# A change to a kernel

A Trainium2 kernel in Tile. Each change is traced through the code before it is run; then its result is given, and at the end why.

## The inputs

From the reference program:

~~~python
D_MODEL = 1024
BATCH = 1
SEQ = 256
DEPTH = 2
GRID_W = 64
CTX_LEN = 256
N_MOD = 9
FFN_HIDDEN = 2816
NORM_EPS = 1e-6
ROPE_BASE = 10000.0
MLA_HEADS = 8
QK_NOPE = 64
QK_ROPE = 32
V_DIM = 64
Q_RANK = 384
KV_RANK = 256
Q_BLOCK = 128
S5_CH = 512
S5_GROUP = 16
S5_GROUPS = S5_CH // S5_GROUP
S5_STATE = 64
S5_MIN_STEP = 1e-3
S5_MAX_STEP = 1e-1
HY_CH = 512
HY_BANDS = 16
HY_EMB = 1 + 2 * HY_BANDS
HY_FILT_HIDDEN = 64
HY_SHORT = 3
HY_DECAY_TARGET = 1e-2
HY_MIN_DECAY = math.log(HY_DECAY_TARGET) / 1.5
HY_MAX_DECAY = math.log(HY_DECAY_TARGET) / 0.3
LRU_CH = 512
LRU_BLOCKS = 8
LRU_BLOCK = LRU_CH // LRU_BLOCKS
LRU_CONV = 4
LRU_C = 8.0
EVEN_IN = Q_RANK + KV_RANK + QK_ROPE + S5_CH
EVEN_MIX = MLA_HEADS * V_DIM + S5_CH
ODD_IN = 3 * HY_CH + 2 * LRU_CH
ODD_MIX = HY_CH + LRU_CH
N_EVEN = (DEPTH + 1) // 2
N_ODD = DEPTH // 2
kernel_name = 'hybrid_mla_s5_hyena_rglru_diffusion_trunk'
~~~

The reference program's inputs, by name, type and shape:

~~~text
x: float32 [1, 256, 1024]
c: float32 [1, 1024]
ctx: float32 [1, 256, 1024]
c_ctx: float32 [1024]
mod_w: float32 [2, 1024, 9216]
mod_b: float32 [2, 9216]
norm_ffn1: float32 [2, 1024]
norm_mix: float32 [2, 1024]
norm_ffn2: float32 [2, 1024]
ffn1_w_gate: float32 [2, 1024, 2816]
ffn1_w_up: float32 [2, 1024, 2816]
ffn1_w_down: float32 [2, 2816, 1024]
ffn2_w_gate: float32 [2, 1024, 2816]
ffn2_w_up: float32 [2, 1024, 2816]
ffn2_w_down: float32 [2, 2816, 1024]
ev_w_in: float32 [1, 1024, 1184]
mla_q_norm: float32 [1, 384]
mla_w_uq: float32 [1, 384, 768]
mla_kv_norm: float32 [1, 256]
mla_w_ukv: float32 [1, 256, 1024]
s5_lambda_re: float32 [1, 2, 32, 64]
s5_lambda_im: float32 [1, 2, 32, 64]
s5_log_step: float32 [1, 2, 32]
s5_b_re: float32 [1, 2, 32, 64, 16]
s5_b_im: float32 [1, 2, 32, 64, 16]
s5_c_re: float32 [1, 2, 32, 16, 64]
s5_c_im: float32 [1, 2, 32, 16, 64]
s5_d: float32 [1, 512]
s5_w_glu: float32 [1, 512, 512]
s5_b_glu: float32 [1, 512]
ev_w_out: float32 [1, 1024, 1024]
od_w_in: float32 [1, 1024, 2560]
hy_conv_w: float32 [1, 3, 1536]
hy_conv_b: float32 [1, 1536]
hy_filt_w1: float32 [1, 33, 64]
hy_filt_b1: float32 [1, 64]
hy_filt_w2: float32 [1, 64, 64]
hy_filt_b2: float32 [1, 64]
hy_filt_w3: float32 [1, 64, 1024]
hy_sin_freq: float32 [1, 2, 64]
hy_bias: float32 [1, 512]
lru_conv_w: float32 [1, 4, 512]
lru_conv_b: float32 [1, 512]
lru_w_a: float32 [1, 2, 8, 64, 64]
lru_b_a: float32 [1, 2, 512]
lru_w_x: float32 [1, 2, 8, 64, 64]
lru_b_x: float32 [1, 2, 512]
lru_lambda: float32 [1, 2, 512]
od_w_out: float32 [1, 1024, 1024]
final_norm: float32 [1024]
~~~

## The kernel

This version passes the check below. Parts that the changes do not touch are left out, as marked.

~~~python
import math
from contextlib import ExitStack
import numpy as np
import concourse.bass as bass
import concourse.tile as tile
from concourse import mybir
F32 = mybir.dt.float32
F32R = mybir.dt.float32r
I32 = mybir.dt.int32
AF = mybir.ActivationFunctionType
ALU = mybir.AluOpType
AX = mybir.AxisListType
PSUM = bass.MemoryType.PSUM
DRAM = bass.MemoryType.DRAM
P = 128
D = 1024
KT = D // P
NTOK = 256
T2 = 2 * NTOK
F = 2816
NF = F // P
CHUNKS = ((0, 6), (6, 14), (14, 22))
EPS = 1e-6
H = 8
HN, HR, HV = 64, 32, 64
QKD = HN + HR
GRID_W = 64
ROPE_BASE = 10000.0
L = 8
SOON = 100
NCH = T2 // L
NG = 32
NPASS = 8
EVEN, ODD = (7, 8, 4), (12, 13, 14)
GPP = 4
HYC = 512
BANDS = 16
MIN_DECAY = math.log(1e-2) / 1.5
MAX_DECAY = math.log(1e-2) / 0.3
LRU_C = 8.0
TWO_PI = 2.0 * math.pi
MAGIC = 12582912.0
CTX, LAT = (0, NTOK), (NTOK, T2)
VEC = {CTX: 1, LAT: 0}
def _split3(value, b1, b2):
    def cut(v, bits):
        m, e = math.frexp(v)
        return math.ldexp(math.floor(m * (1 << bits)), e - bits)
    p1 = cut(value, b1)
    p2 = cut(value - p1, b2)
    return p1, p2, float(np.float32(value - p1 - p2))
PI_PARTS = _split3(TWO_PI, 9, 11)
LN_PARTS = _split3(math.log(2.0), 9, 11)
class Builder:
    def __init__(self, tc, ctx, t, out):
        self.tc, self.nc, self.t, self.out = tc, tc.nc, t, out
        pool = lambda name, bufs, **kw: ctx.enter_context(tc.tile_pool(name=name, bufs=bufs, **kw))
        self.cst = pool("cst", 1)
        self.rawp = pool("rawp", 4)
        self.wp = pool("wp", 4)
        self.sm = pool("sm", 4)
        self.pmm = pool("pmm", 6, space=PSUM)
        self.psm = pool("psm", 2, space=PSUM)
        self.dram = pool("dram", 1, space=DRAM)
        for p, k in ((self.cst, 8), (self.sm, 8)):
            p.tile([P, k], F32, tag="pad", name=f"pad{k}")
        self.n = 0
        self.bg = []
        self.stage = None
        self.last_act = None
        self.done = None
        self.keep = tc.keep_in_program_order
    def uid(self, s):
        self.n += 1
        return f"{s}_{self.n}"
    def phase(self, **tags):
        if self.stage is not None:
            self.stage.close()
        self.stage, self.pools = ExitStack(), {}
        for tag, bufs in tags.items():
            p = self.stage.enter_context(self.tc.tile_pool(name=self.uid(tag), bufs=bufs, reuse_waits="tile"))
            self.pools[tag] = p
    def slot(self, tag, shape, dt=F32):
        return self.pools[tag].tile(shape, dt, tag=tag, name=self.uid(tag))
    def small(self, shape, tag, dt=F32, bufs=4):
        return self.sm.tile(shape, dt, tag=tag, name=self.uid(tag), bufs=bufs)
    def const(self, shape, name, src=None, dt=F32):
        tl = self.cst.tile(shape, dt, tag=name, name=name)
        if src is not None:
            self.nc.sync.dma_start(tl, src)
        return tl
    def pm(self):
        return self.pmm.tile([P, T2], F32, tag="mm", name=self.uid("mm"))
    def ps(self):
        return self.psm.tile([P, T2], F32, tag="ps", name=self.uid("ps"))
    def start(self, gen, rate):
        self.bg.append([gen, rate, 0.0])
    def tick(self, n=1):
        for job in list(self.bg):
            job[2] += n * job[1]
            while job[2] >= 1.0:
                job[2] -= 1.0
                try:
                    next(job[0])
                except StopIteration:
                    self.bg.remove(job)
                    break
    def drain(self):
        while self.bg:
            self.tick()
    def need(self, l, m):
        while (l, m) not in self.mod:
            self.tick()
        return self.mod[l, m]
    def wload(self, src, n, tag=None):
        nc = self.nc
        raw = self.rawp.tile([P, 1024], F32, tag="raw", name=self.uid("raw"))
        nc.sync.dma_start(raw[:, :n], src)
        if tag is None:
            w = self.wp.tile([P, 2, 1024], F32R, tag="w", name=self.uid("w"))
            hi, lo = w[:, 0], w[:, 1]
        else:
            hi, lo = (self.slot(tag, [P, 1024], F32R) for _ in range(2))
        nc.scalar.copy(hi[:, :n], raw[:, :n])
        nc.vector.tensor_sub(lo[:, :n], raw[:, :n], hi[:, :n])
        return hi, lo
    def mm3(self, ps, w, x, first=True, last=True, keep=False):
        mm = self.nc.tensor.matmul
        if keep:
            mm = lambda *a, **k: self.keep(self.nc.tensor.matmul(*a, **k))
        n = len(w)
        for i, ((wh, wl), (xh, xl)) in enumerate(zip(w, x)):
            mm(ps, lhsT=wh, rhs=xh, start=first and i == 0, stop=False)
            mm(ps, lhsT=wh, rhs=xl, start=False, stop=False)
            r = mm(ps, lhsT=wl, rhs=xh, start=False, stop=last and i == n - 1)
        return r
    def split(self, hi, lo, src):
        self.nc.scalar.copy(hi, src)
        self.nc.vector.tensor_sub(lo, src, hi)
    def mod_fix(self, l, m, raw, src, i0, i1):
        nc = self.nc
        n = i1 - i0
        c = src.shape[-1]
        o = raw[:, i0:i1, :c]
        b = self.modb[:, l, m, i0:i1].unsqueeze(2).to_broadcast([P, n, c])
        nc.vector.tensor_add(o, src, b)
        if m % 3 == 1:
            g = self.gain[:, l * 3 + m // 3, i0:i1].unsqueeze(2).to_broadcast([P, n, c])
            nc.vector.scalar_tensor_tensor(o, o, 1.0, g, op0=ALU.add, op1=ALU.mult)
        elif m in (2, 8):
            nc.vector.tensor_scalar(o, o, 0.5, None, op0=ALU.mult)
    def mod_first(self, i):
        nc, t = self.nc, self.t
        ps = self.pm()
        for r in range(2):
            w = self.mw0[i][r]
            for g in range(4):
# ... lines 158 to 164 left out
                )
        x = self.small([P, 2 * P], "nt", bufs=4)
        nc.scalar.copy(x, ps[:, : 2 * P])
        yield
# ... lines 169 to 172 left out
    def mod_setup(self):
        nc, t = self.nc, self.t
        self.sc = self.slot("sc", [P, 2, D])
        self.junk = self.slot("junk", [P, D])
        nc.sync.dma_start(self.sc, t["c2"])
        if self.last_act is None:
            nc.scalar.activation(self.sc, self.sc, AF.Silu)
        else:
            with self.tc.issue_after(self.last_act.ins):
                nc.scalar.activation(self.sc, self.sc, AF.Silu)
    def mod_job(self, lms):
        nc, t = self.nc, self.t
        for l, m in lms:
            raw = self.const([P, KT, 2], f"mraw{l}_{m}")
            for dt in range(KT):
                w = self.slot("m", [P, D])
                nc.sync.dma_start(w, t["modw"][l, m * KT + dt])
                for v in range(1 if l and m > 4 else 2):
                    self.keep(
                        nc.vector.tensor_tensor_reduce(
                            self.junk, w, self.sc[:, v, :], 1.0, 0.0, ALU.mult, ALU.add, raw[:, dt, v : v + 1]
                        )
                    )
# ... lines 196 to 199 left out
    def rstd(self, accs, inv):
        return self.rstd_rows(*self.rstd_stats(accs, inv))
    def rstd_stats(self, accs, inv):
        rb, y, steps = self.rstd_steps(accs, inv)
        for _ in steps:
            pass
        return rb, y
    def rstd_steps(self, accs, inv):
# ... lines 208 to 210 left out
        rb = self.ps()
        st = (rb[:, n * P : n * P + n]) if n * P < T2 else self.ps()[:, :n]
        for j, a in enumerate(cols):
            self.keep(nc.tensor.matmul(st[:, j : j + 1], lhsT=a, rhs=inv, start=True, stop=True))
        v = self.small([P, 4], "rs_v")[:, :n]
        y = self.small([P, 4], "rs_y")[:, :n]
        a = self.small([P, 4], "rs_a")[:, :n]
        k, dv = self.keep, nc.vector
        def steps():
            k(dv.tensor_scalar(v, st, EPS, None, op0=ALU.add))
            k(dv.tensor_scalar(y.bitcast(I32), v.bitcast(I32), -0.5, 1597463007.0, op0=ALU.mult, op1=ALU.add))
            k(dv.tensor_scalar(v, v, -0.5, None, op0=ALU.mult))
            yield
            cs = [slice(j, j + 1) for j in range(n)]
            for _ in range(3):
                for c in cs:
                    k(dv.scalar_tensor_tensor(a[:, c], y[:, c], v[:, c], y[:, c], op0=ALU.mult, op1=ALU.mult))
                for c in cs:
                    k(dv.scalar_tensor_tensor(y[:, c], a[:, c], 1.5, y[:, c], op0=ALU.add, op1=ALU.mult))
                yield
        return rb, y, steps()
    def rstd_rows(self, rb, y):
        n = y.shape[-1]
        for j in range(n):
            self.keep(
                self.nc.tensor.matmul(
                    rb[:, j * P : (j + 1) * P], lhsT=y[:, j : j + 1].to_broadcast([P, P]), rhs=self.ident, start=True, stop=True
                )
            )
        return rb[:, : n * P]
    def square_add(self, acc, x, first):
        nc = self.nc
        if first:
            nc.scalar.activation(acc, x, AF.Square)
        else:
            n = x.shape[-1]
            sq = self.small([P, NTOK], "sq", bufs=2) if n == NTOK else self.slot("p", [P, n])
            nc.scalar.activation(sq, x, AF.Square)
            nc.vector.tensor_add(acc, acc, sq)
    def stat(self, i, h):
        if i == 0:
            self.acc[h] = self.small([P, NTOK], "acc", bufs=2)
        self.square_add(self.acc[h], self.res[:, i, h[0] : h[1]], i == 0)
    def norm_tile(self, l, k, i, h, x, keep=True):
# ... lines 255 to 257 left out
        v = VEC[h]
        y = self.small([P, NTOK], "nt", bufs=4)
        (self.keep if keep else lambda ins: ins)(
            nc.vector.scalar_tensor_tensor(
# ... lines 262 to 269 left out
    def norm_proj(self, l, k, halves, srcs, lead=None, spare=None):
        ws = [self.ready, self.wload(srcs[1], D, spare), self.wload(srcs[2], D)] if spare else None
        xs = [self.slot("x", [P, 2, T2], F32R) for _ in range(KT)]
        if lead is not None:
            ws = self.w0
            first = self.tc.high_priority
            pss = [self.pm() for _ in srcs]
            with first(offset=SOON):
                mods = [lead(i) for i in range(KT)]
                st = self.rstd_stats([self.acc[h] for h in halves], self.inv_d)
                next(mods[0])
                rb = self.rstd_rows(*st)
                for h in halves:
                    self.rb[h] = rb[:, h[0] : h[1]]
            for i in range(KT):
                with first(offset=SOON):
                    if i + 1 < KT:
                        next(mods[i + 1])
# ... lines 288 to 293 left out
        pss = [self.pm() for _ in srcs]
        first = lambda: self.tc.high_priority(offset=SOON)
        if len(halves) == 1:
            ws = [self.wload(s, D) for s in srcs]
            h = halves[0]
            self.rb[h] = self.rstd_rows(*self.stats(h))
            tile = lambda i: self.norm_tile(l, k, i, h, xs[i])
            with first():
                low = tile(0)
            for i in range(KT):
                with first():
                    nxt = tile(i + 1) if i + 1 < KT else None
                    low()
                low = nxt
# ... lines 308 to 312 left out
        def front(j):
            if j < len(todo):
                h, i = todo[j]
                if j == KT:
                    self.rb[h] = self.rstd_rows(*self.st[:2])
                low[j] = self.norm_tile(l, k, i, h, xs[i], keep=j > 1)
        with first():
            front(0)
        for j, (h, i) in enumerate(todo):
            with first():
                front(j + 1)
                low[j]()
                if j == 3:
                    self.st = self.rstd_steps([self.acc[halves[1]]], self.inv_d)
                if 3 <= j < 7:
                    next(self.st[2], None)
            for w, ps in zip(ws, pss):
                self.mm3(ps[:, h[0] : h[1]], self.wparts(w, KT)[i : i + 1], self.parts(xs[i : i + 1], *h), i == 0, i == KT - 1, keep=True)
        return xs, pss
    def parts(self, xs, c0, c1):
        return [(x[:, 0, c0:c1], x[:, 1, c0:c1]) for x in xs]
    def wparts(self, w, n, m=P, o=0):
        return [(w[0][:, o + i * m : o + (i + 1) * m], w[1][:, o + i * m : o + (i + 1) * m]) for i in range(n)]
    def down(self, blocks, xs, gate, halves, last, n, after=None):
# ... lines 337 to 350 left out
        for h in halves:
            for m, (i, w, ps) in enumerate(ws):
                for j in range(n):
                    if h is halves[1] and (m, j) == (0, 5):
                        with self.tc.high_priority(offset=SOON):
                            st = self.stats(halves[0])
                    self.mm3(
                        ps[:, h[0] : h[1]], self.wparts(w, n)[j : j + 1], self.parts(xs[j : j + 1], *h), j == 0, j == n - 1, keep=True
                    )
                self.residual(i, ps, gate, h, last)
                if h is halves[1] and m == 1:
                    with self.tc.high_priority(offset=SOON):
                        self.rb[halves[0]] = self.rstd_rows(*st)
    def stats(self, h):
        return self.rstd_stats([self.acc[h]], self.inv_d)
    def residual(self, i, ps, gate, h, last):
        c0, c1 = h
        r = self.res[:, i, c0:c1]
        self.nc.vector.scalar_tensor_tensor(
            r, ps[:, c0:c1], gate[:, i, VEC[h] : VEC[h] + 1], r, op0=ALU.mult, op1=ALU.add
        )
        if last:
            self.stat(i, h)
            if self.done is not None:
                self.done(i, h)
    def blocks(self, idx, n=3):
        return [self.t["wgu"][idx, b // 2, b % 2] for b in range(n)]
    def ffn(self, l, k, halves, after=None, spare=None, lead=None):
# ... lines 379 to 386 left out
        for f0, f1 in CHUNKS:
            hid = []
            for f in range(f0, f1):
                for g in range(2):
                    if 2 * f + g == len(pss):
                        pss.append(self.pm())
                        w = self.wload(wgu[f, g], D)
                        self.mm3(pss[-1][:, lo:hi], self.wparts(w, KT), self.parts(xs, lo, hi))
# ... lines 395 to 399 left out
                self.split(hd[:, 0, lo:hi], hd[:, 1, lo:hi], s[:, 1, lo:hi])
                hid.append(hd)
                self.tick(2)
            gate = self.need(l, 3 * k + 2)
            self.down(lambda i: t["wd"][idx, i][:, f0 * P : f1 * P], hid, gate, halves, f1 == NF, f1 - f0, after)
    def ffn_last(self, l, k, xs):
        nc, t = self.nc, self.t
        idx = 2 * l + k // 2
        n = NTOK
        with self.tc.high_priority(offset=SOON):
            rb = self.slot("g", [P, n])
            nc.scalar.copy(rb, self.rstd([self.acc[LAT]], self.inv_d))
        gate = self.need(l, 3 * k + 2)
        for f0, f1 in CHUNKS:
            hid = []
            for f in range(f0, f1):
# ... lines 416 to 428 left out
                self.split(hd[:, 0, n:T2], hd[:, 1, n:T2], s[:, 1, :])
                hid.append(hd)
            if f1 == NF:
                self.done = self.final_tiles()
            self.down(lambda i: t["wd"][idx, i][:, f0 * P : f1 * P], hid, gate, [LAT], f1 == NF, f1 - f0)
    def unscaled(self, l, k, xs):
        nc = self.nc
        sh, sc = self.mod[l, 3 * k], self.mod[l, 3 * k + 1]
        def done(i, h):
            x, r, g = xs[i], self.res[:, i, h[0] : h[1]], sc[:, i, 0:1]
            with self.tc.high_priority(offset=SOON):
                nc.scalar.activation(x[:, 0, :NTOK], r, AF.Copy, scale=g)
                nc.vector.scalar_tensor_tensor(x[:, 1, :NTOK], r, g, x[:, 0, :NTOK], op0=ALU.mult, op1=ALU.subtract)
        for i, x in enumerate(xs):
            self.split(x[:, 0, NTOK : NTOK + 2], x[:, 1, NTOK : NTOK + 2], sh[:, i, 0:1].to_broadcast([P, 2]))
        return done
    def proj(self, name, blk, xs, c0, c1):
        w = self.wload(self.t[name][blk], D)
        ps = self.pm()
        self.mm3(ps[:, c0:c1], self.wparts(w, KT), self.parts(xs, c0, c1))
        return ps
    def out_proj(self, name, l, xs, halves, after=None):
        self.down(lambda i: self.t[name][i], xs, self.need(l, 5), halves, True, KT, after)
    def _round(self, eng, out, x, scale):
        eng.tensor_scalar(out, x, scale, MAGIC, op0=ALU.mult, op1=ALU.add)
        eng.tensor_scalar(out, out, MAGIC, None, op0=ALU.subtract)
    def _reduce(self, eng, x, k, tmp, parts):
        for c in parts:
            eng.tensor_scalar(tmp, k, c, None, op0=ALU.mult)
            eng.tensor_sub(x, x, tmp)
    def _wrap(self, eng, x, tmp):
        eng.tensor_scalar(tmp, x, MAGIC, MAGIC, op0=ALU.add, op1=ALU.subtract)
        eng.tensor_sub(x, x, tmp)
# ... lines 462 to 552 left out
    def s5_chunk(self, q):
# ... lines 554 to 571 left out
        e.tensor_add(bbi, bbi, t16)
        nc.gpsimd.memset(pk[:, 128:144], 0.0)
        nc.scalar.copy(pkv[0:64], bbr[0:64])
        nc.scalar.copy(pkv[64:128], bbi[64:128])
        nc.scalar.mul(bank[:, 256:512], bank[:, 256:512], self.sig[:, 0:1])
        yield
        def pw(name, d, j0, n):
            a = s[name][:, :, q * 8 + d * 4 : q * 8 + d * 4 + 4].rearrange("p j g -> p g j")
            a = a[:, :, ::-1] if d else a
            return a[:, :, j0 : j0 + n].unsqueeze(3).to_broadcast([P, 4, n, 16])
        for d in range(2):
            mb = self.slot("mb", [P, 4, 8, 16])
            tt = tm[:, :512].rearrange("p (g j c) -> p g j c", g=4, j=8)
            bx = lambda x: x[:, d * 4 : d * 4 + 4, :].unsqueeze(2).to_broadcast([P, 4, 8, 16])
            e.tensor_mul(mb, pw("pa", d, d, 8), bx(bbr))
            e.tensor_mul(tt, pw("pb", d, d, 8), bx(bbi))
            e.tensor_add(mb, mb, tt)
            yield
            ps = self.ps()
            for i in range(4):
                nc.tensor.transpose(ps[:, i * P : (i + 1) * P], mb[:, i].rearrange("p s c -> p (s c)"), self.ident)
            mbt = self.slot("mbt", [P, 4 * P])
            nc.scalar.copy(mbt, ps)
            nc.sync.dma_start(self.d_mb[q][:, d * 4 : d * 4 + 4, :].rearrange("p g c -> p (g c)"), mbt)
            yield
        gs = []
        for d in range(2):
            o = self.slot("gs", [P, 4, 9, 16])
            tt = tm[:, :576].rearrange("p (g j c) -> p g j c", g=4, j=9)
            cx = lambda x: x[:, d * 4 : d * 4 + 4, :].unsqueeze(2).to_broadcast([P, 4, 9, 16])
            e.tensor_mul(o, pw("pa", d, 0, 9), cx(cr))
            e.tensor_mul(tt, pw("pb", d, 0, 9), cx(ci))
            e.tensor_add(o, o, tt)
            gs.append(o)
            nc.sync.dma_start(self.d_g[q][:, d * 4 : d * 4 + 4, :], o[:, :, 1 - d : 9 - d, :].rearrange("p g j c -> p g (j c)"))
            yield
        pv = self.ps()
        for d in range(2):
            for i in range(4):
                k = d * 4 + i
                nc.tensor.matmul(
                    pv[i * 32 : i * 32 + 32, d * P : (d + 1) * P],
                    lhsT=pk[:, k * 16 : k * 16 + 32],
                    rhs=gs[d][:, i, d : d + 8, :].rearrange("p j c -> p (j c)"),
                    start=True,
                    stop=True,
                    tile_position=(0, i * 32),
                )
        vt = self.slot("vt", [P, 240])
        nc.scalar.copy(vt[:, 112:240], pv[:, 0:P])
        nc.vector.tensor_add(vt[:, 112:128], vt[:, 112:128], pv[:, 2 * P - 16 : 2 * P])
        nc.scalar.copy(vt[:, 0:112], pv[:, P : 2 * P - 16])
        nc.sync.dma_start(self.d_v[q], vt)
        yield
        et = self.slot("et", [P, 2, 8, 64])
        er, a = et[:, 0], et[:, 1]
        e.memset(a[:, :, 0:1], 0.0)
        for i, tn in enumerate(s["turns"]):
            w = 1 << i
            e.tensor_add(a[:, :, w : 2 * w], a[:, :, :w], tn[:, g8].unsqueeze(2).to_broadcast([P, 8, w]))
            if w in (4, 32):
                x = a[:, :, 1 : 2 * w] if w == 4 else a[:, :, 8 : 2 * w]
                self._wrap(e, x, tm[:, : 8 * x.shape[-1]].rearrange("p (g c) -> p g c", g=8))
        nc.scalar.activation(er, a, AF.Sin, scale=math.pi)
        nc.scalar.activation(a, a, AF.Sin, scale=self.sig[:, 2:3])
        nc.scalar.activation(er, er, AF.Square)
        nc.scalar.activation(er, er, AF.Identity, scale=-2.0, bias=1.0)
        yield
        nc.sync.dma_start(self.d_e[q], et)
        yield
    def s5_prepare(self):
        dt = lambda nm, shape: [self.dram.tile(shape, F32, tag=f"{nm}{q}", name=f"{nm}{q}") for q in range(NPASS)]
        self.d_mb = dt("d_mb", [P, 8, P])
        self.d_g = dt("d_g", [P, 8, P])
        self.d_v = dt("d_v", [P, 240])
        self.d_e = dt("d_e", [P, 2, 8, 64])
        yield from self.s5_small()
        for q in range(NPASS):
            yield from self.s5_chunk(q)
    def even_mixer(self):
        nc, t = self.nc, self.t
        both = [CTX, LAT]
        blk = t["ev_in"]
        xs, pss = self.norm_proj(0, 1, both, [blk[i] for i in EVEN], spare="x")
        qn = self.const([P, 5], "qkvn", t["qkvn"])
        ropet = self.const([P, NTOK], "rope")
        nc.sync.dma_start(ropet[64:128], t["rope"])
        st = {}
        def low(pss):
            o = []
            for i, ps in enumerate(pss):
                if i % 2 == 0:
                    x = self.slot("p", [P, 2, T2])
                nc.scalar.copy(x[:, i % 2, :], ps)
                o.append(x[:, i % 2, :])
            return o
        def low_norm(tiles, inv, g0):
            acc = self.slot("p", [P, T2])
            for i, x in enumerate(tiles):
                self.square_add(acc, x, i == 0)
            rb = self.rstd([acc], inv)
            o = []
            for i, x in enumerate(tiles):
                nc.vector.scalar_tensor_tensor(x, x, qn[:, g0 + i : g0 + i + 1], rb, op0=ALU.mult, op1=ALU.mult)
                y = self.slot("c", [P, 2, T2], F32R)
                self.split(y[:, 0, :], y[:, 1, :], x)
                o.append(y)
            return o
        ckv = low(pss[:2])
        cq = low(pss[2:] + [self.proj("ev_in", i, xs, 0, T2) for i in (5, 6)])
        st["kr"] = self.slot("kr", [P, T2])
        self.rope(st["kr"], self.proj("ev_in", 9, xs, 0, T2), ropet)
        d_u = self.dram.tile([512, L, NCH], F32, name="d_u")
        d_y = self.dram.tile([NG, L, 16, NCH], F32, name="d_y")
        ut = [self.slot("x", [P, 16, NCH]) for _ in range(2)]
        for i in range(4):
            u = self.slot("q", [P, L, NCH])
            nc.scalar.copy(u, self.proj("ev_in", i, xs, 0, T2).rearrange("p (c s) -> p s c", s=L))
            nc.scalar.dma_start(d_u[i * P : (i + 1) * P], u)
            if i == 0:
                st["ckv"] = low_norm(ckv, self.inv_kv, 3)
            elif i == 1:
                st["cq"] = low_norm(cq, self.inv_q, 0)
            if i % 2:
                h = i // 2
                for s in range(L):
                    r = L - 1 - s
                    nc.scalar.dma_start(
                        ut[h][r * 16 : (r + 1) * 16],
                        d_u[h * 256 : (h + 1) * 256, s, :].rearrange("(g c) n -> c g n", c=16),
                    )
        def values_in():
            wv = self.wload(t["wuv"], D)
            vt = self.slot("v", [P, 2, 512]), self.slot("v", [P, 2, 512])
            vt = [vt[j // 2][:, j % 2, :] for j in range(4)]
            ckv = st["ckv"]
            for j in range(4):
                ps = self.pm()
                for i in range(2):
                    xh, xl = (ckv[i][:, a, j * P : (j + 1) * P] for a in range(2))
                    wh, wl = (wv[a][:, i * 512 : (i + 1) * 512] for a in range(2))
                    nc.tensor.matmul(ps, lhsT=xh, rhs=wh, start=i == 0, stop=False)
                    nc.tensor.matmul(ps, lhsT=xl, rhs=wh, start=False, stop=False)
                    nc.tensor.matmul(ps, lhsT=xh, rhs=wl, start=False, stop=i == 1)
                nc.scalar.copy(vt[j], ps)
            return vt
        def keys(p):
            k = self.slot("q", [P, 2, T2])
            ps = self.pm()
            self.mm3(ps, self.wparts(st["wk"], 2, o=p * 256), self.parts(st["ckv"], 0, T2))
            for h in range(2):
                nc.scalar.copy(k[0:64, h, :], ps[h * 64 : (h + 1) * 64])
                nc.gpsimd.dma_start(k[64:96, h, :], st["kr"][64:96])
            return k
        def queries(p):
            wq = self.wload(t["wuq"][p], 768)
            q = self.slot("q", [P, 2, T2])
            for h in range(2):
                ps = self.pm()
                self.mm3(ps, self.wparts(wq, 3, o=h * 384), self.parts(st["cq"], 0, T2))
                self.rope(q[:, h, :], ps, ropet)
            return q
        vt = values_in()
        st["wk"] = self.wload(t["wuk"], D)
        qs, ks = [], []
        passes = iter(range(NPASS + 1))
        state = [None]
        def s5_begin():
            i = next(passes, None)
            state.append(None if i is None or i == NPASS else self.s5_states(i, ut))
            return i
        def s5_end(i):
            if i:
                self.s5_out(i - 1, ut, d_y, state[i])
        for p in range(4):
            ks.append(keys(p))
            i = s5_begin() if p else None
            qs.append(queries(p))
            s5_end(i)
        os = []
        pend = None
        for h in range(H + 1):
            i = s5_begin()
            pr = self.scores(qs[h // 2][:, h % 2, :], ks[h // 2][:, h % 2, :]) if h < H else None
            s5_end(i)
            if h == H:
                fin = self.s5_act(d_u, d_y)
            if pend is not None:
                pts = self.probs_t(pend)
                if h % 2 == 1:
                    first = pts
                else:
                    os.append(self.values(h - 2, vt, (first, pts)))
            pend = pr
        os += self.s5_glu(*fin)
        self.out_proj("ev_out", 0, os, both, self.t["wgu"][1, 0, 0])
    def rope(self, o, ps, ropet):
        nc = self.nc
        nc.scalar.copy(o[0:96, 0:NTOK], ps[0:96, 0:NTOK])
        nc.scalar.copy(o[0:64, NTOK:T2], ps[0:64, NTOK:T2])
        tmp = self.small([P, NTOK], "nt", bufs=4)
        nc.vector.tensor_mul(o[64:96, NTOK:T2], ps[64:96, NTOK:T2], ropet[64:96])
        nc.vector.tensor_mul(tmp[64:96], ps[96:128, NTOK:T2], ropet[96:128])
        nc.vector.tensor_add(o[64:96, NTOK:T2], o[64:96, NTOK:T2], tmp[64:96])
    def scores(self, q, k):
        nc = self.nc
        scale = QKD ** -0.5
        out = []
        for h, nk in ((CTX, NTOK), (LAT, T2)):
            pr = self.slot("p", [P, 2, T2])[:, :, :nk]
            st = self.small([P, 4, 2], "sm_st")
            both = self.pm() if nk == NTOK else None
            pss = []
            for j in range(2):
                ps = both[:, j * nk : (j + 1) * nk] if both is not None else self.pm()
                c = h[0] + j * P
                nc.tensor.matmul(ps, lhsT=q[0:96, c : c + P], rhs=k[0:96, :nk], start=True, stop=True)
                pss.append(ps)
            if both is not None:
                nc.vector.reduce_max(st[:, 0, :], both.rearrange("p (j k) -> p j k", j=2), axis=AX.X)
            else:
                for j in range(2):
                    nc.vector.reduce_max(st[:, 0, j : j + 1], pss[j], axis=AX.X)
            nc.vector.tensor_scalar(st[:, 1, :], st[:, 0, :], -scale, None, op0=ALU.mult)
            for j in range(2):
                nc.scalar.activation(
                    pr[:, j, :], pss[j], AF.Exp, bias=st[:, 1, j : j + 1], scale=scale, accum_out=st[:, 2, j : j + 1]
                )
            nc.vector.reciprocal(st[:, 3, :], st[:, 2, :])
            for j in range(2):
                r = st[:, 3, j : j + 1]
                if nk == NTOK:
                    nc.vector.tensor_scalar(pr[:, j, :], pr[:, j, :], r, None, op0=ALU.mult)
                else:
                    nc.scalar.activation(pr[:, j, :], pr[:, j, :], AF.Copy, scale=r)
            out.append(pr)
        return out
    def probs_t(self, prs):
        nc = self.nc
        out = []
        for pr, nk in zip(prs, (NTOK, T2)):
            nkt = nk // P
            pt = self.slot("c", [P, nkt, NTOK])
            if nkt == 2:
                ps = self.pm()
                for j in range(2):
                    for i in range(2):
                        nc.tensor.transpose(ps[:, (i * 2 + j) * P : (i * 2 + j + 1) * P], pr[:, j, i * P : (i + 1) * P], self.ident)
                nc.scalar.copy(pt, ps.rearrange("p (i q) -> p i q", i=2))
            else:
                for j in range(2):
                    ps = self.pm()
                    for i in range(4):
                        nc.tensor.transpose(ps[:, i * P : (i + 1) * P], pr[:, j, i * P : (i + 1) * P], self.ident)
                    nc.scalar.copy(pt[:, :, j * P : (j + 1) * P], ps.rearrange("p (k q) -> p k q", q=P))
            out.append(pt)
        return out
    def values(self, h0, vt, pts):
        nc = self.nc
        po = self.pm()
        for s, (c0, c1) in enumerate((CTX, LAT)):
            n = 2 * (s + 1)
            for i in range(n):
                for h in range(2):
                    nc.tensor.matmul(
                        po[h * 64 : (h + 1) * 64, c0:c1],
                        lhsT=vt[i][:, (h0 + h) * 64 : (h0 + h + 1) * 64],
                        rhs=pts[h][s][:, i, :],
                        start=i == 0,
                        stop=i == n - 1,
                        tile_position=(0, h * 64),
                    )
        o = self.slot("q", [P, 2, T2], F32R)
        self.split(o[:, 0, :], o[:, 1, :], po)
        return o
    def s5_states(self, q, ut):
        nc = self.nc
        mb = self.slot("x", [P, 8, P])
        nc.sync.dma_start(mb, self.d_mb[q])
        et = self.slot("x", [P, 2, 512])
        nc.sync.dma_start(et, self.d_e[q].rearrange("p e g c -> p e (g c)"))
        er, ei = et[:, 0], et[:, 1]
        u = ut[q // 4][:, (q % 4) * 4 : (q % 4) * 4 + 4, :]
        rev = lambda a: a.rearrange("p (t c) -> p t c", t=2)[:, :, ::-1]
        px = self.ps()
        for k in range(8):
            g = k % 4
            o = px[:, k * NCH : (k + 1) * NCH]
            if k < 4:
                nc.tensor.matmul(o, lhsT=mb[:, k, :], rhs=u[:, g, :], start=True, stop=True)
            else:
                nc.tensor.matmul(o.rearrange("p (t c) -> p t c", t=2), lhsT=mb[:, k, :], rhs=rev(u[:, g, :]), start=True, stop=True)
        ta, tb = self.slot("x", [P, 2, 512]), self.slot("x", [P, 2, 512])
        hh = self.slot("hh", [P, 512])
        x, y, gg = ta[:, 0], ta[:, 1], tb[:, 0]
        def cross(o, a):
            nc.vector.tensor_mul(o[0:64], a[64:128], ei[64:128])
            nc.vector.tensor_mul(o[64:128], a[0:64], ei[0:64])
        nc.vector.tensor_mul(x, px, er)
        cross(y, px)
        nc.vector.tensor_sub(x, x, y)
        rz = tb[:, 1].rearrange("p (g c) -> p g c", g=8)
        nc.gpsimd.memset(rz[:, :, 0:1], 0.0)
        nc.scalar.copy(rz[:, :, 1:NCH], self.s5["rho"][:, q * 8 : q * 8 + 8].unsqueeze(2).to_broadcast([P, 8, NCH - 1]))
        nc.vector.tensor_tensor_scan(gg, tb[:, 1], x, 0.0, op0=ALU.mult, op1=ALU.add)
        nc.vector.tensor_mul(x, gg, er)
        cross(y, gg)
        hv = hh.rearrange("p (g c) -> p g c", g=8)
        xv, yv = (a.rearrange("p (g c) -> p g c", g=8) for a in (x, y))
        nc.gpsimd.memset(hv[:, :, 0:1], 0.0)
        nc.vector.tensor_add(hv[:, :, 1:NCH], xv[:, :, 0 : NCH - 1], yv[:, :, 0 : NCH - 1])
        return hv
    def s5_out(self, q, ut, d_y, hv):
        nc = self.nc
        u = ut[q // 4][:, (q % 4) * 4 : (q % 4) * 4 + 4, :]
        rev = lambda a: a.rearrange("p (t c) -> p t c", t=2)[:, :, ::-1]
        gm = self.slot("x", [P, 8, P])
        nc.sync.dma_start(gm, self.d_g[q])
        tz = self.slot("x", [P, 4, P])
        dv = self.d_v[q].rearrange("(g c) m -> c g m", g=4)[0:16]
        for r in range(L):
            nc.sync.dma_start(tz[r * 16 : (r + 1) * 16], dv[:, :, r * 16 : r * 16 + P])
        py = self.ps()
        for g in range(4):
            o = py[:, g * NCH : (g + 1) * NCH]
            nc.tensor.matmul(o, lhsT=tz[:, g, :], rhs=u[:, g, :], start=True, stop=False)
            nc.tensor.matmul(o, lhsT=gm[:, g, :], rhs=hv[:, g, :], start=False, stop=False)
            nc.tensor.matmul(o.rearrange("p (t c) -> p t c", t=2), lhsT=gm[:, 4 + g, :], rhs=rev(hv[:, 4 + g, :]), start=False, stop=True)
        ys = self.small([P, 4, NCH], "ys", bufs=2)
        nc.scalar.copy(ys, py[:, : 4 * NCH].rearrange("p (g c) -> p g c", g=4))
        nc.gpsimd.dma_start(d_y[q * 4 : (q + 1) * 4].rearrange("g s c n -> (s c) g n"), ys)
    def s5_act(self, d_u, d_y):
        nc, t = self.nc, self.t
        dsk = self.const([P, 4], "s5_d", t["s5_d"])
        ys, yp = [], []
        for i in range(4):
            uy = self.slot("x", [P, 2, T2])
            nc.sync.dma_start(uy[:, 0, :], d_u[i * P : (i + 1) * P].rearrange("p s c -> p (s c)"))
            for g in range(8):
                nc.sync.dma_start(
                    uy[g * 16 : (g + 1) * 16, 1, :].rearrange("p (s n) -> p s n", s=L), d_y[i * 8 + g].rearrange("s c n -> c s n")
                )
            y = uy[:, 1, :]
            nc.vector.scalar_tensor_tensor(y, uy[:, 0, :], dsk[:, i : i + 1], y, op0=ALU.mult, op1=ALU.add)
            nc.scalar.activation(y, y, AF.Gelu_apprx_tanh)
            sp = self.slot("x", [P, 2, T2], F32R)
            self.split(sp[:, 0, :], sp[:, 1, :], y)
            ys.append(y)
            yp.append(sp)
        return ys, yp
    def s5_glu(self, ys, yp):
        nc, t = self.nc, self.t
        bgl = self.const([P, 4], "s5_bg", t["s5_bg"])
        by = lambda a, o: a.rearrange(f"p ({o}) -> p s c", s=L)
        os = []
        for i in range(4):
            w = self.wload(t["s5_glu"][i], 512)
            ps = self.pm()
            self.mm3(ps, self.wparts(w, 4), self.parts(yp, 0, T2))
            sg = self.slot("p", [P, 2, T2])
            s, z = sg[:, 0, :], sg[:, 1, :]
            nc.scalar.activation(s, ps, AF.Sigmoid, bias=bgl[:, i : i + 1])
            nc.vector.tensor_mul(by(z, "c s"), by(ys[i], "s c"), by(s, "s c"))
            o = self.slot("q", [P, 2, T2], F32R)
            self.split(o[:, 0, :], o[:, 1, :], z)
            os.append(o)
        return os
    def hyena_prepare(self):
        nc, t = self.nc, self.t
        e = nc.vector
        self.d_f = self.dram.tile([P, 3, 2, HYC], F32, name="d_f")
        hp = self.slot("y", [P, 1024])
        nc.sync.dma_start(hp[0:64, : 4 + 64 + 64 + NTOK], t["hy_mlp"])
        b1, b2, f1, f2 = (hp[0:64, i : i + 1] for i in range(4))
        w1, w2, zt = hp[0:33, 4:68], hp[0:64, 68:132], hp[0:33, 132 : 132 + NTOK]
        w3 = self.slot("y", [P, 1024])
        nc.sync.dma_start(w3[0:64], t["hy_w3"])
        yield
        ht = self.slot("y", [P, 4, NTOK])
# ... lines 951 to 963 left out
        for j in range(2):
# ... lines 965 to 973 left out
            e.tensor_sub(s[:, 1, :], fl[:, 0, :], fl[:, 1, :])
            sd.append(s)
            yield
        dft = self.slot("y", [P, 2, T2])
# ... lines 978 to 1002 left out
    def lru_decay(self):
# ... lines 1004 to 1006 left out
        self.kap = self.const([P, 2, 4], "kap")
        z, s, q, o = (self.small([P, 2, 4], f"kap{i}", bufs=1) for i in range(4))
        v.scalar_tensor_tensor(z, lam, -1.0, lam, op0=ALU.mult, op1=ALU.min)
        self.nc.scalar.activation(z, z, AF.Exp)
# ... lines 1011 to 1024 left out
    def odd_mixer(self):
        nc, t = self.nc, self.t
        v = nc.vector
        N = NTOK
        both = [CTX, LAT]
        xs, pss = self.norm_proj(1, 1, both, [t["od_in"][i] for i in ODD], spare="g")
        pss.append(self.proj("od_in", 15, xs, 0, T2))
        cw = self.const([P, 12, 4], "hy_cw", t["hy_cw"])
        hb = self.const([P, 4], "hy_b", t["hy_b"])
# ... lines 1034 to 1038 left out
        for i in range(4):
# ... lines 1040 to 1043 left out
            for tap, o0, o1, i0 in ((0, 2, N, 0), (1, 1, N, 0), (3, 0, N - 1, 1)):
                v.scalar_tensor_tensor(
                    xv[:, :, o0:o1], pv[:, :, i0 : i0 + o1 - o0], lw[:, i, tap : tap + 1], xv[:, :, o0:o1], op0=ALU.mult, op1=ALU.add
                )
            lx.append(xc)
        def conv(i, o):
            p = self.proj("od_in", i, xs, *LAT)[:, N:T2]
            nc.scalar.activation(o, p, AF.Identity, bias=cw[:, i, 3:4], scale=cw[:, i, 1:2])
            v.scalar_tensor_tensor(o[:, 1:N], p[:, 0 : N - 1], cw[:, i, 0:1], o[:, 1:N], op0=ALU.mult, op1=ALU.add)
            v.scalar_tensor_tensor(o[:, 0 : N - 1], p[:, 1:N], cw[:, i, 2:3], o[:, 0 : N - 1], op0=ALU.mult, op1=ALU.add)
            return o
# ... lines 1055 to 1059 left out
        for i in range(4):
            if i % 2 == 0:
                wg = self.rawp.tile([P, 2, 4, P], F32, tag="raw", name=self.uid("wg"))
# ... lines 1063 to 1101 left out
        def later(k, low):
            with self.tc.high_priority(offset=-low):
                for _ in range(k):
                    next(lru)
        uu = self.slot("hy", [P, 4, N])
        pts = [self.ps() for _ in range(2)]
        def turn(i):
            for j in range(2):
                nc.tensor.transpose(pts[j][:, i * P : (i + 1) * P], uu[:, i, j * P : (j + 1) * P], self.ident)
# ... lines 1111 to 1136 left out
        for f in range(2):
            pr, pi = self.pm(), self.pm()
            for j in range(2):
                nc.tensor.matmul(pr, lhsT=dft[:, j, f * P : (f + 1) * P], rhs=ut[:, j, :], start=j == 0, stop=j == 1)
            for j in range(2):
                nc.tensor.matmul(pi, lhsT=dft[:, j, (2 + f) * P : (3 + f) * P], rhs=ut[:, j, :], start=j == 0, stop=j == 1 and f == 1)
# ... lines 1143 to 1145 left out
            tm = self.slot("x", [P, 2, HYC])
            v.tensor_mul(yr[:, f, :], pr, fr[:, f, :])
            v.tensor_mul(tm[:, 0, :], pi, fi[:, f, :])
            v.tensor_sub(yr[:, f, :], yr[:, f, :], tm[:, 0, :])
            v.tensor_mul(yi[:, f, :], pr, fi[:, f, :])
            v.tensor_mul(tm[:, 1, :], pi, fx[:, f, :])
            v.tensor_add(yi[:, f, :], yi[:, f, :], tm[:, 1, :])
        later(4, 150)
        os = []
        for i in range(4):
            v.tensor_mul(lg[:, i], lg[:, i], hs[i, 0][:, N:T2])
            o = self.slot("g", [P, 2, T2], F32R)
            self.split(o[:, 0, N:T2], o[:, 1, N:T2], lg[:, i])
            os.append(o)
        for i in range(4):
            ps = self.pm()
# ... lines 1162 to 1168 left out
            self.split(o[:, 0, N:T2], o[:, 1, N:T2], z)
            os.append(o)
        self.xl = [self.slot("hy", [P, 2, T2], F32R) for _ in range(KT)]
        self.done = self.unscaled(1, 2, self.xl)
        self.out_proj("od_out", 1, os, [LAT])
        self.done = None
    def final_tiles(self):
        nc = self.nc
        self.fin = [[self.pm() for _ in range(2)] for _ in range(2)]
        def done(i, h):
            y = self.slot("g", [P, NTOK])
            nc.scalar.activation(y, self.res[:, i, h[0] : h[1]], AF.Copy, scale=self.gain[:, 6, i : i + 1])
            for j in range(2):
                nc.tensor.transpose(self.fin[j][i // 4][:, i % 4 * P : (i % 4 + 1) * P], y[:, j * P : (j + 1) * P], self.ident)
        return done
    def final(self):
        nc = self.nc
        _, r = self.rstd_stats([self.acc[LAT]], self.inv_d)
        for j in range(2):
            for q in range(2):
                y = self.slot("g", [P, T2])
                if q:
                    nc.scalar.activation(y, self.fin[j][q], AF.Copy, scale=r[:, j : j + 1])
                else:
                    nc.vector.tensor_scalar(y, self.fin[j][q], r[:, j : j + 1], None, op0=ALU.mult)
                (nc.scalar if q else nc.sync).dma_start(self.out[j, :, q * T2 : (q + 1) * T2], y)
    def build(self):
# ... lines 1196 to 1198 left out
        self.res = self.const([P, KT, T2], "res")
        s5p = dict.fromkeys(("sb0", "sb1", "pa", "pb", "bank", "tm", "mb", "mbt", "vt", "et"), 1)
        self.phase(x=8, h=10, sc=1, junk=1, m=2, **s5p, gs=2, ct=1)
        self.ct = self.slot("ct", [P, KT, 32])
# ... lines 1203 to 1210 left out
        for n, nm in ((D, "inv_d"), (384, "inv_q"), (256, "inv_kv")):
            tl = self.const([P, 1], nm)
            nc.gpsimd.memset(tl, 1.0 / n)
            invs.append(tl)
        self.inv_d, self.inv_q, self.inv_kv = invs
        small = lambda: [
# ... lines 1217 to 1220 left out
        for i in range(KT):
            if i == 6:
                w = self.slot("sc", [P, 2, 4, 2 * P])
                self.mw0.append([w[:, r] for r in range(2)])
            else:
                self.mw0.append([self.slot("m" if i == 5 else "h", [P, 4, 2 * P]) for _ in range(2)])
            for r in range(2):
                nc.sync.dma_start(self.mw0[i][r], t["modw0"][i, :, r])
            if i == 0:
                small()
            if i < 2:
                self.w0 += [self.wload(t["wgu"][0, i, g], D) for g in range(2)]
        with self.tc.high_priority(offset=SOON):
            for i in range(KT):
                for h in both:
# ... lines 1236 to 1240 left out
        self.drain()
        self.phase(x=10, hh=2, p=5, c=5, v=2, kr=1, q=8)
        self.even_mixer()
        self.phase(x=8, sc=1, junk=1, m=3, y=7, h=10)
# ... lines 1245 to 1256 left out
def _constants():
# ... lines 1258 to 1261 left out
    col = np.tile(np.arange(GRID_W, dtype=f32), rows)
# ... lines 1263 to 1301 left out
def _layout(i):
    cat, tr = np.concatenate, np.transpose
    def pcol(v):
        return v.reshape(v.shape[:-1] + (v.shape[-1] // P, P))
    def wtile(w):
        k, n = w.shape
        return w.reshape(k // P, P, n // P, P).transpose(2, 1, 0, 3).reshape(n // P, P, k)
# ... lines 1309 to 1320 left out
    for l in range(2):
        for f in ("ffn1", "ffn2"):
            gu.append(np.stack([wtile(i[f + "_w_gate"][l]), wtile(i[f + "_w_up"][l])], axis=1))
            dn.append(wtile(i[f + "_w_down"][l]))
    o["wgu"], o["wd"] = np.stack(gu), np.stack(dn)
    w = i["ev_w_in"][0]
    kr = w[:, 640:672]
    krsw = cat([kr[:, 16:], kr[:, :16]], axis=1)
    o["ev_in"] = wtile(cat([w[:, 672:], w[:, :640], np.zeros((D, 64), w.dtype), kr, krsw], axis=1))
    o["qkvn"] = cat([i["mla_q_norm"][0].reshape(3, P), i["mla_kv_norm"][0].reshape(2, P)], axis=0).T
    wq = i["mla_w_uq"][0].reshape(384, H, QKD)
# ... lines 1332 to 1337 left out
    def lanes(a):
        r = a.reshape((2, NPASS, GPP) + a.shape[2:])
        r = np.moveaxis(r, 3, 0)
        r = np.swapaxes(r, 1, 2)
        r = r.reshape((64, 64) + a.shape[3:])
        return cat([r, r], axis=0)
# ... lines 1344 to 1377 left out
def _launch_body(tc, aps, out):
    with ExitStack() as ctx:
        Builder(tc, ctx, aps, out).build()
def kernel(**inputs):
# ... lines 1382 to 1386 left out
    for name, a in arrays.items():
        aps[name] = nc.dram_tensor(f"in_{name}_dram", a.shape, mybir.dt.from_np(a.dtype), kind="ExternalInput").ap()
    out = nc.dram_tensor("out_0_dram", (2, P, D), F32, kind="ExternalOutput").ap()
    with tile.TileContext(nc, schedule_with_timeline_sim=True) as tc:
        _launch_body(tc, aps, out)
    r = _run(nc, [{f"in_{k}_dram": a for k, a in arrays.items()}], core_ids=[0])
# ... lines 1393 to 1395 left out
~~~

## The check

Each version is built for the chip and then run in the instruction-level simulator with its race detector on. The run must end, and the outputs must be finite and agree with the reference within bounds. A version can fail by a data race, a semaphore race, a deadlock, NaN or inf, wrong values, a read of memory that it has not written, or a refusal by the build. The simulator fills memory that was never written with NaN and refuses most reads of bytes that still belong to an earlier tile. Tile gives a tile its slot at its first write; tiles of one tag take their slots in the order in which the code first writes them, while other ready work may be reordered; a deadlock over slots is found when the kernel is built. The race detector takes semaphore waits and drains, with what follows from them, as order. Queue order serves between TensorE's matmuls and transposes, except in the row-tile case below; on another engine it does not order a compute instruction's write after an earlier compute instruction's read, whatever the distance. It also counts as data races, when nothing orders them, two engines on one PSUM bank and 32-partition quadrant, reads included; two matmuls from different row tiles of one tiling mode into one bank and quadrant; and two Pool instructions in which different Q7 cores both read or both write the same 16 partitions, the cores being counted from each operand's start partition. A wait on an engine's compute instruction covers its earlier compute instructions. Most reads of SBUF or PSUM bytes last written under another tensor's name are refused, padding included.

## Change 1, to the kernel above

~~~diff
--- before.py
+++ after.py
@@ -62,7 +62,7 @@
         self.pmm = pool("pmm", 6, space=PSUM)
         self.psm = pool("psm", 2, space=PSUM)
         self.dram = pool("dram", 1, space=DRAM)
-        for p, k in ((self.cst, 8), (self.sm, 8)):
+        for p, k in ((self.cst, 136), (self.sm, 40)):
             p.tile([P, k], F32, tag="pad", name=f"pad{k}")
         self.n = 0
         self.bg = []
@@ -622,6 +622,12 @@
         nc.vector.tensor_add(vt[:, 112:128], vt[:, 112:128], pv[:, 2 * P - 16 : 2 * P])
         nc.scalar.copy(vt[:, 0:112], pv[:, P : 2 * P - 16])
         nc.sync.dma_start(self.d_v[q], vt)
+        dv = self.d_v[q]
+        for g in range(4):
+            nc.gpsimd.dma_start(
+                self.d_z[q][:, g, :].rearrange("(r c) m -> r c m", r=L),
+                bass.AP(dv.tensor, dv.offset + g * 32 * 240, [[16, L], [240, 16], [1, P]]),
+            )
         yield
         et = self.slot("et", [P, 2, 8, 64])
         er, a = et[:, 0], et[:, 1]
@@ -644,6 +650,7 @@
         self.d_mb = dt("d_mb", [P, 8, P])
         self.d_g = dt("d_g", [P, 8, P])
         self.d_v = dt("d_v", [P, 240])
+        self.d_z = dt("d_z", [P, 4, P])
         self.d_e = dt("d_e", [P, 2, 8, 64])
         yield from self.s5_small()
         for q in range(NPASS):
@@ -721,7 +728,7 @@
             self.mm3(ps, self.wparts(st["wk"], 2, o=p * 256), self.parts(st["ckv"], 0, T2))
             for h in range(2):
                 nc.scalar.copy(k[0:64, h, :], ps[h * 64 : (h + 1) * 64])
-                nc.gpsimd.dma_start(k[64:96, h, :], st["kr"][64:96])
+                nc.vector.tensor_copy(k[64:96, h, :], st["kr"][64:96])
             return k
         def queries(p):
             wq = self.wload(t["wuq"][p], 768)
@@ -743,16 +750,16 @@
         def s5_end(i):
             if i:
                 self.s5_out(i - 1, ut, d_y, state[i])
-        for p in range(4):
-            ks.append(keys(p))
-            i = s5_begin() if p else None
-            qs.append(queries(p))
-            s5_end(i)
         os = []
         pend = None
+        ks.append(keys(0))
+        qs.append(queries(0))
         for h in range(H + 1):
             i = s5_begin()
             pr = self.scores(qs[h // 2][:, h % 2, :], ks[h // 2][:, h % 2, :]) if h < H else None
+            p = h // 2 + 1
+            if p < 4:
+                (qs if h % 2 else ks).append((queries if h % 2 else keys)(p))
             s5_end(i)
             if h == H:
                 fin = self.s5_act(d_u, d_y)
@@ -847,9 +854,9 @@
     def s5_states(self, q, ut):
         nc = self.nc
         mb = self.slot("x", [P, 8, P])
-        nc.sync.dma_start(mb, self.d_mb[q])
+        nc.gpsimd.dma_start(mb, self.d_mb[q])
         et = self.slot("x", [P, 2, 512])
-        nc.sync.dma_start(et, self.d_e[q].rearrange("p e g c -> p e (g c)"))
+        nc.gpsimd.dma_start(et, self.d_e[q].rearrange("p e g c -> p e (g c)"))
         er, ei = et[:, 0], et[:, 1]
         u = ut[q // 4][:, (q % 4) * 4 : (q % 4) * 4 + 4, :]
         rev = lambda a: a.rearrange("p (t c) -> p t c", t=2)[:, :, ::-1]
@@ -871,14 +878,14 @@
         cross(y, px)
         nc.vector.tensor_sub(x, x, y)
         rz = tb[:, 1].rearrange("p (g c) -> p g c", g=8)
-        nc.gpsimd.memset(rz[:, :, 0:1], 0.0)
+        nc.vector.memset(rz[:, :, 0:1], 0.0)
         nc.scalar.copy(rz[:, :, 1:NCH], self.s5["rho"][:, q * 8 : q * 8 + 8].unsqueeze(2).to_broadcast([P, 8, NCH - 1]))
         nc.vector.tensor_tensor_scan(gg, tb[:, 1], x, 0.0, op0=ALU.mult, op1=ALU.add)
         nc.vector.tensor_mul(x, gg, er)
         cross(y, gg)
         hv = hh.rearrange("p (g c) -> p g c", g=8)
         xv, yv = (a.rearrange("p (g c) -> p g c", g=8) for a in (x, y))
-        nc.gpsimd.memset(hv[:, :, 0:1], 0.0)
+        nc.vector.memset(hv[:, :, 0:1], 0.0)
         nc.vector.tensor_add(hv[:, :, 1:NCH], xv[:, :, 0 : NCH - 1], yv[:, :, 0 : NCH - 1])
         return hv
     def s5_out(self, q, ut, d_y, hv):
@@ -886,11 +893,9 @@
         u = ut[q // 4][:, (q % 4) * 4 : (q % 4) * 4 + 4, :]
         rev = lambda a: a.rearrange("p (t c) -> p t c", t=2)[:, :, ::-1]
         gm = self.slot("x", [P, 8, P])
-        nc.sync.dma_start(gm, self.d_g[q])
+        nc.gpsimd.dma_start(gm, self.d_g[q])
         tz = self.slot("x", [P, 4, P])
-        dv = self.d_v[q].rearrange("(g c) m -> c g m", g=4)[0:16]
-        for r in range(L):
-            nc.sync.dma_start(tz[r * 16 : (r + 1) * 16], dv[:, :, r * 16 : r * 16 + P])
+        nc.gpsimd.dma_start(tz, self.d_z[q])
         py = self.ps()
         for g in range(4):
             o = py[:, g * NCH : (g + 1) * NCH]
@@ -899,7 +904,7 @@
             nc.tensor.matmul(o.rearrange("p (t c) -> p t c", t=2), lhsT=gm[:, 4 + g, :], rhs=rev(hv[:, 4 + g, :]), start=False, stop=True)
         ys = self.small([P, 4, NCH], "ys", bufs=2)
         nc.scalar.copy(ys, py[:, : 4 * NCH].rearrange("p (g c) -> p g c", g=4))
-        nc.gpsimd.dma_start(d_y[q * 4 : (q + 1) * 4].rearrange("g s c n -> (s c) g n"), ys)
+        nc.scalar.dma_start(d_y[q * 4 : (q + 1) * 4].rearrange("g s c n -> (s c) g n"), ys)
     def s5_act(self, d_u, d_y):
         nc, t = self.nc, self.t
         dsk = self.const([P, 4], "s5_d", t["s5_d"])
~~~

### Trace

1. The diff, hunk by hunk.
 - `__init__`: the pad tiles widen, 8 to 136 columns in `cst` and 8 to 40 in `sm`, which adds 512 B and 128 B per partition.
 - `s5_chunk`: after the store into `self.d_v[q]`, four Pool-queue DMAs copy from `d_v[q]`, through a hand-built `bass.AP`, into `self.d_z[q]`.
 - `s5_prepare`: eight new DRAM tiles `d_z`, each [128, 4, 128].
 - `keys`: the `kr` rows 64..95 are copied by Vector instead of a Pool-queue DMA.
 - The `even_mixer` loop: only `keys(0)` and `queries(0)` precede the head loop. The other pairs move inside it, and S5 passes start at h=0. Tags `q`, `c`, `p`, `x`, `w`, `mm` and `ps` are involved.
 - `s5_states`: the `mb` and `et` loads move to the Pool queue, and two memsets move to Vector.
 - `s5_out`: `gm` loads from the Pool queue, `tz` comes from one `d_z` load, and the `ys` store moves to the Activation queue.

2. Pads. Growth is 640 B. The `cst` total depends on omitted lines (`build` and others), so no sum can be formed, and nothing printed shows an overflow.

3. The `d_z` address. Does the new pattern select the same elements as the old load?
 - Old: `tz[r*16+c, g, m] = d_v[g*32+c, r*16+m]`.
 - New source: g*7680 + 16r + 240c + m.
 - For g=0, r=0, c=0 it starts at 0. For g=2, r=3, c=5 it starts at 15360+48+1200 = 16608, which is row 69, column 48, and 2*32+5 = 69. The last element is 23040+112+3600+127 = 26879, below 128*240 = 30720.
 - The destination `(r c)` has 8*16 = 128 rows. The four copies fill all four `g`, so every byte of `d_z[q]` is written before `tz` reads it.
 The values agree. A DRAM source may repeat or overlap. The AP keeps `dv.tensor`, the tensor that the `vt` store writes, so an access history by tensor sees the dependency. The printed lines do not show that tracking's internals.

4. The `kr` copy. `st["kr"][64:96]` is written by `rope` at `o[0:96, 0:NTOK]` and `o[64:96, NTOK:T2]`, so all 512 columns of rows 64..95 exist. Source and destination both start at partition 64, and both are fp32 SBUF. The copy is legal on Vector.

5. Engine moves in S5. The `rz[:, :, 0:1]` and `hv[:, :, 0:1]` memsets are SBUF writes and legal on Vector. Columns 1..63 still come from the Scalar copy and the Vector add. The moved DMAs are plain fp32 copies between SBUF and DRAM, none with a transpose. The Trainium skill's DMA page ties only transpose to HWDGE and cast or accumulate to SWDGE, so these fit either queue. Nothing fails here.

6. Index bookkeeping of the new head loop.
 - h=0: i=0, scores use `ks[0]`, `qs[0]`; p=1, `keys(1)`.
 - h=1: i=1, scores use pair 0; p=1, `queries(1)`; `s5_out(0, state[1])`. `state` starts as `[None]`, so `state[1]` is pass 0's result.
 - h=2: scores use `ks[1]`, `qs[1]`, both present; `keys(2)`.
 - h=4: `keys(3)`. h=5: `queries(3)`. h=6: p=4, none.
 - h=8: i=8 appends None, `s5_out(7, state[8])`, then `s5_act`.
 All eight `d_y` parts are written in code before `s5_act`. The indices close.

7. Tags `q`, `hh`, `w`, `x`. At most a few `k`, `q` and `o` tiles are live against `q=8`, and eight `os` tiles at the end. For `hh`, pass i reuses the slot of pass i-2, whose reader `s5_out(i-2)` comes earlier in code. For `w`, `wk` now lives to h=4, with wv, wk, wq0 and wq1 filling four slots. wq2 can take wv's slot, and wq3 at h=5 comes after the last use of `wk`. For `x`, two `ut`, four tiles of a state and two of an output make 8 of 10. These close.

8. Tag `c`, with `c=5` in the unchanged call `self.phase(x=10, hh=2, p=5, c=5, v=2, kr=1, q=8)`. Who holds the slots when `probs_t` first wants one?
 - `low_norm(ckv, ...)` takes one `c` tile for each of `pss[:2]`: 2 slots.
 - `low_norm(cq, ...)` takes one for each of `pss[2:]` (one tile, since `EVEN` has three) plus projections 5 and 6: 3 slots.
 - The sum is 5 of 5.
 Readers of the `ckv` pair: `values_in` and `keys(0..3)`. Readers of the `cq` three: `queries(0..3)`. In the old order all eight calls preceded the head loop, so every `c` slot was free for `pt = self.slot("c", [P, nkt, NTOK])`. In the new order the `ckv` pair is last read at h=4 and the `cq` three at h=5.

9. First trips with that fact.
 - h=1: `pend` is the result of h=0, so `probs_t(pend)` runs. Its transposes fill one `mm` tile, and `nc.scalar.copy(pt, ...)` is the first write of the sixth `c` tile. No slot is free. The second half fills two more `mm` tiles whose copies wait the same way. Three of the 6 `mm` banks are held.
 - h=2: the three `mm` tiles of `scores` fit in the remaining banks and are released by `reduce_max` and `Exp`, and `keys(2)` takes one and releases it. Then `probs_t` for head 1 fills three more whose copies also need `c`. Six banks are held.
 - Still h=2: `values(0, ...)` asks for `po = self.pm()`, and its first matmul reads `pts[h][s]`, the unwritten `pt` tiles.

10. Could reordering save it by running `keys(3)` and `queries(3)` early? `keys(3)` opens `ps = self.pm()` after `po` in code, and tiles of one tag are first written in code order, so its matmul cannot precede the first write of `po`. That write needs the `pt` tiles, which need `c` slots, and those need `keys(3)` to have read the `ckv` pair. The circle is pt -> release of `ckv` -> `keys(3)` -> its `mm` tile -> `po` -> pt. Ignoring tag order, the six banks held by uncopied transposes leave no bank for `keys(3)` either. `high_priority` does not wrap these calls, and no line frees or adds a `c` slot. The `cq` tiles offer no way out, since `queries(2)` at h=3 and `queries(3)` at h=5 also open `mm` tiles later than `po`.

11. Weighing. The address math, engine changes and loop indices hold. The space growth is small and undecidable from the printed lines, and the DRAM alias is only a small doubt. The `c` exhaustion follows from printed counts, does not depend on timing, and arises on every schedule. It would be met while slots are assigned during the build, before the simulator could see values or races. The forecast is a slot deadlock.

Verdict before the run: it deadlocks (chance of passing: 4 in 100).

### Result

The version deadlocked.

~~~text
DeadlockException: Deadlock detected!
Tile c_676_4804 (needed by I-4810, InstTensorCopy from kernel.py::827) is waiting for a slot of tag 'c' of pool 'c_526' (bufs=5); all of that tag's slots are held by c_593_4350, c_594_4354, c_607_4439, c_608_4443, c_609_4447.
Tile w_862_5682 (needed by I-5683, InstTensorCopy from kernel.py::124) is waiting for a slot of tag 'w' of pool 'wp' (bufs=4); all of that tag's slots are held by w_627_4573, w_721_5002, w_776_5256, w_857_5658.
Tile raw_881_5788 (needed by I-5789, InstDMACopy from kernel.py::118) is waiting for a slot of tag 'raw' of pool 'rawp' (bufs=4); all of that tag's slots are held by raw_861_5680, raw_866_5704, raw_871_5728, raw_876_5752.
If the tiles on a line above must be live at the same time, raise bufs= for their tag or give some of them another tag.
  line 1395, in kernel: with tile.TileContext(nc, schedule_with_timeline_sim=True) as tc:
~~~

## Trying a fix

Steps 8 to 10 found it: `c_676_4804` is the waiting `pt`, and the five named holders are the `ckv` and `cq` tiles. A repair must issue every `keys` and `queries` call before the first `probs_t`; this adds no space, unlike a larger `c`.

~~~diff
--- before.py
+++ after.py
@@ -758,7 +758,7 @@
             i = s5_begin()
             pr = self.scores(qs[h // 2][:, h % 2, :], ks[h // 2][:, h % 2, :]) if h < H else None
-            p = h // 2 + 1
-            if p < 4:
-                (qs if h % 2 else ks).append((queries if h % 2 else keys)(p))
+            for p in ((1,), (2, 3))[h] if h < 2 else ():
+                ks.append(keys(p))
+                qs.append(queries(p))
             s5_end(i)
             if h == H:
~~~

Pair 1 is built at h=0, pairs 2 and 3 at h=1, all ahead of `probs_t` in code, so the `c` readers never wait for `po`. Tag `q` reaches 8 of 8, and the first `o` takes a slot of pair 0, last read by the scores of h=1. Tag `c` then needs four of five. The `w` and `raw` waits should go with it. Left over are the pad space and the hand-built `d_z` source, which the deadlock may have hidden. Chance of passing: 77 in 100.

The patched version passed the check.

The run confirms that with these calls moved up the build ends and the check passes; the patched version was not run on a chip. The patch cures the fault but gives up interleaving pairs 2 and 3 with heads 2 to 5. "must issue every" is too strong: `queries(3)` could follow the first `probs_t` if it came before that of h=2. A `c` of nine is another place to mend, its space untested.

## Why change 1 failed

The rule that decides is the check's: tiles of one tag are first written in code order, so work that frees a slot cannot go ahead if it needs a tile first written in code after a tile of the same tag that is itself blocked. Here that tag is `mm`, and the blocked tile is `po`. Before the change, the `for p in range(4):` loop ran every `keys` and `queries` call ahead of the head loop, so all readers of the five `c` tiles preceded the first `pt` and `po`.

On a chip. The build stops while the instructions are being ordered, so no program exists and nothing reaches a chip.

The trace in hindsight. The forecast was right, and steps 8 to 10 decided it. The message confirms the five holders.

Steps 1 and 2 are false on the pads: "adds 512 B and 128 B per partition" and "Growth is 640 B". The `sm` pool has bufs=4 and its pad carries no `bufs=`, so 32 more fp32 columns in four slots add 512 B there, 1024 B with `cst`. This did not affect the outcome.

Step 2 left the space total open because of omitted lines. The patched version keeps both pads as the change set them and adds no tile or slot, and it builds, so the space fits. It also keeps `d_z` and its hand-built source, so the doubt of step 3 closes for the build and the simulator only.

To carry over. When a loop is reordered so that producers of new tiles of a tag run before the last readers of its old ones, count the tag's live tiles at each trip against `bufs`, and check whether those last readers need a tile, of any tag, first written in code after a tile of the same tag that cannot be written until the new tiles have their slots.
